# A change to a kernel

A Trainium2 kernel in Tile for eight cores. Each change is traced through the code before it is run; then its result is given, and at the end why.

## The inputs

From the reference program:

~~~python
D_MODEL = 1024
BATCH = 1
SEQ = 512
DEPTH = 2
N_MEM = 256
CONV_CH = D_MODEL // 2
CONV_WIDTH = 31
DIFF_HEADS = 4
DIFF_HEAD_DIM = 64
DIFF_V_DIM = 2 * DIFF_HEAD_DIM
DIFF_QK = DIFF_HEADS * 2 * DIFF_HEAD_DIM
DIFF_WIDTH = DIFF_HEADS * DIFF_V_DIM
IN_COLS = 2 * CONV_CH + 2 * DIFF_QK + DIFF_WIDTH
Q_BLOCK = 128
REL_BUCKETS = 32
REL_MAX_DIST = 128
RWKV_HEAD_DIM = 64
RWKV_HEADS = D_MODEL // RWKV_HEAD_DIM
DECAY_LORA = 64
ICLR_LORA = 64
GATE_LORA = 160
GN_EPS = 64e-5
XATTN_HEADS = 4
XATTN_HEAD_DIM = D_MODEL // XATTN_HEADS
FFN_HIDDEN = 4 * D_MODEL
N_EVEN = (DEPTH + 1) // 2
N_ODD = DEPTH // 2
NORM_EPS = 1e-6
kernel_name = 'hybrid_conv_diffattn_rwkv7_encoder'
~~~

The reference program's inputs, by name, type and shape, before any split over the cores:

~~~text
x: bfloat16 [1, 512, 1024]
mem: bfloat16 [1, 256, 1024]
rel_bias_table: bfloat16 [32, 4]
norm_mix: bfloat16 [2, 1024]
norm_xattn: bfloat16 [2, 1024]
norm_mem: bfloat16 [2, 1024]
norm_ffn: bfloat16 [2, 1024]
norm_final: bfloat16 [1024]
ab_w_in: bfloat16 [1, 1024, 2560]
ab_w_out: bfloat16 [1, 1024, 1024]
conv_w: bfloat16 [1, 31, 512]
conv_b: bfloat16 [1, 512]
conv_ln_g: bfloat16 [1, 512]
conv_ln_b: bfloat16 [1, 512]
diff_lq1: bfloat16 [1, 64]
diff_lk1: bfloat16 [1, 64]
diff_lq2: bfloat16 [1, 64]
diff_lk2: bfloat16 [1, 64]
diff_subln_g: bfloat16 [1, 128]
rwkv_mu: bfloat16 [1, 6, 1024]
rwkv_w_r: bfloat16 [1, 1024, 1024]
rwkv_w_k: bfloat16 [1, 1024, 1024]
rwkv_w_v: bfloat16 [1, 1024, 1024]
rwkv_w_o: bfloat16 [1, 1024, 1024]
rwkv_w0: bfloat16 [1, 2, 1024]
rwkv_w1: bfloat16 [1, 2, 1024, 64]
rwkv_w2: bfloat16 [1, 2, 64, 1024]
rwkv_a0: bfloat16 [1, 2, 1024]
rwkv_a1: bfloat16 [1, 2, 1024, 64]
rwkv_a2: bfloat16 [1, 2, 64, 1024]
rwkv_g1: bfloat16 [1, 1024, 160]
rwkv_g2: bfloat16 [1, 160, 1024]
rwkv_k_k: bfloat16 [1, 1024]
rwkv_k_a: bfloat16 [1, 1024]
rwkv_r_k: bfloat16 [1, 16, 64]
rwkv_ln_g: bfloat16 [1, 1024]
rwkv_ln_b: bfloat16 [1, 1024]
xattn_w_q: bfloat16 [2, 1024, 1024]
xattn_w_kv: bfloat16 [2, 1024, 2048]
xattn_w_o: bfloat16 [2, 1024, 1024]
ffn_w_up: bfloat16 [2, 1024, 4096]
ffn_w_down: bfloat16 [2, 4096, 1024]
~~~

## The kernel

This version passes the check below. Parts that the changes do not touch are left out, as marked.

~~~python
import math
from contextlib import ExitStack
import numpy as np
import concourse.bass as bass
from concourse import mybir
from concourse.kernels.custom_comms import mesh
ALL = ("core_a", "core_b", "hbm")
HEAD = ("core_a", "core_b")
RG = [list(range(8))]
BF = mybir.dt.bfloat16
F16 = mybir.dt.float16
F32 = mybir.dt.float32
ACT = mybir.ActivationFunctionType
OP = mybir.AluOpType
# ... lines 15 to 17 left out
def input_shard_spec():
    return {
        "rel_bias_table": (None, HEAD),
        "conv_w": (None, None, ALL),
        "conv_b": (None, ALL),
# ... lines 23 to 49 left out
def kernel(tc, ins, outs):
    nc = tc.nc
    V, S, G, T, SP = nc.vector, nc.scalar, nc.gpsimd, nc.tensor, nc.sync
# ... lines 53 to 62 left out
    fdram = nc.dram_tensor("relvec", [1, 1024], BF)
    dbgn = []
    def dbg(name, ap):
        if DBG is None:
            return
        d = nc.dram_tensor("dbg_" + name, list(ap.shape), ap.dtype)
        SP.dma_start(out=d[:], in_=ap)
        DBG.append("dbg_" + name)
    def after(dma, inst):
        if inst is not None:
# ... lines 73 to 78 left out
    with (
        tc.sbuf_pool(name="const", bufs=1) as cp,
        tc.sbuf_pool(name="wt", bufs=1) as wp,
        tc.sbuf_pool(name="act", bufs=1) as ap_,
        tc.sbuf_pool(name="tmp", bufs=1) as tp,
        tc.psum_pool(name="ps", bufs=8) as pp,
    ):
        st = ExitStack()
        l0 = st.enter_context(tc.sbuf_pool(name="l0", bufs=1))
        S.preload_act_table_set("natural_log_exp_and_others")
        pid = SP.partition_id()
        pidA = S.partition_id()
        def ps(dtype=F32, name="mm"):
            return pp.tile([128, 512 if dtype == F32 else 1024], dtype, name=name, tag="mm")
# ... lines 93 to 105 stand in the diff
            out=win[:, :, 4:6, :].rearrange("p k a c -> p k (a c)"),
# ... lines 107 to 131 stand in the diff
                SP.dma_start(
# ... lines 133 to 144 stand in the diff
        ones = cp.tile([128, 128], BF, name="ones")
        V.memset(ones[:], 1.0)
        cst = cp.tile([128, 8], F32, name="cst")
        V.memset(cst[:, 0:1], 1e-6)
        V.memset(cst[:, 1:2], 1e-5)
        V.memset(cst[:, 2:3], 64e-5 * RS * RS)
        eps6, eps5, epsg = cst[:, 0:1], cst[:, 1:2], cst[:, 2:3]
        flip = cp.tile([128, 128], BF, name="flip")
        G.memset(flip[:], 1.0)
        G.affine_select(out=flip[:], in_=flip[:], pattern=[[1, 128]], compare_op=OP.is_equal, fill=0.0, base=-127, channel_multiplier=1)
        identh = cp.tile([128, 128], F16, name="identh")
        V.tensor_copy(identh[:], ident[:])
        ident2 = cp.tile([128, 64], BF, name="ident2")
        V.tensor_tensor(out=ident2[:], in0=ident[:, 0:64], in1=ident[:, 64:128], op=OP.add)
        zero = cp.tile([128, 128], BF, name="zero")
        V.memset(zero[:], 0.0)
        gv0 = cp.tile([128, 16], F32, name="gv0")
        gv = cp.tile([128, 128], F32, name="gv")
        gv2 = cp.tile([128, 64], F32, name="gv2")
        t0 = ps(BF)
        T.transpose(t0[:, 0:16], bank0[:], ident[0:16, 0:16])
        V.tensor_copy(gv0[:], t0[:, 0:16])
        def rms(h, goff, name, g=gv):
            sq = tp.tile([128, 8, 64], BF, name="sq")
            S.activation(sq[:], h[:], ACT.Square)
            hg = tp.tile([128, 8, 64], F32, name="hg")
            V.tensor_tensor(out=hg[:], in0=h[:], in1=g[:, goff : goff + 8].unsqueeze(2).to_broadcast([128, 8, 64]), op=OP.mult)
            ss = ps()
            for k in range(8):
                T.matmul(ss[:, 0:64], ones[:], sq[:, k, :], start=(k == 0), stop=(k == 7))
            rs = tp.tile([128, 64], F32, name="rs")
            S.activation(rs[:], ss[:, 0:64], ACT.Ln, scale=1.0 / 1024, bias=eps6)
            S.activation(rs[:], rs[:], ACT.Exp, scale=-0.5)
            hn = tp.tile([128, 8, 64], F16, name="hn")
            V.tensor_tensor(out=hn[:], in0=hg[:], in1=rs[:].unsqueeze(1).to_broadcast([128, 8, 64]), op=OP.mult)
            return hn
        def gather_h(hn, name):
            hall = ap_.tile([128, 8, 512], F16, name="hall", tag="hall")
            mesh.tile_mesh_allgather_device(tc, hall[:], hn[:].rearrange("p k t -> p (k t)"), "R p f -> S p R f", replica_groups=RG)
            return hall[:].rearrange("p r (k t) -> p r k t", k=8)
        def load_big(src, name, inst):
            w = wp.tile([128, 8, 1024], BF, name=name, tag="wbig", bufs=3)
            sv = src.rearrange("(k p) c -> p k c", p=128)
            for q in range(2):
                after(SP.dma_start(out=w[:, 4 * q : 4 * q + 4, :], in_=sv[:, 4 * q : 4 * q + 4, :]), inst)
            return w
        def big(w, *acts):
            o = ps()
            n = 8 * len(acts)
            for d in range(8):
                for i, (a, k) in enumerate((a, k) for a in acts for k in range(8)):
                    T.matmul(o[:, d * 64 : d * 64 + 64], w[:, k, d * 128 : d * 128 + 128], a[:, k, :], start=(i == 0), stop=(i == n - 1))
            return o
        XT = wp.tile([128, 8, 512], BF, name="XT", tag="u8", bufs=3)
        xsq = wp.tile([128, 8, 512], BF, name="xsq", tag="u8", bufs=3)
        for t in range(4):
            t0 = ps(BF)
# ... lines 202 to 284 stand in the diff
            s_ = s4[t]
            mx = l0.tile([128, 1], F32, name="mx", bufs=2)
            V.reduce_max(out=mx[:], in_=s_[:], axis=AX.X)
            V.tensor_scalar(out=mx[:], in0=mx[:], scalar1=-1.0, scalar2=None, op0=OP.mult)
            p_ = l0.tile([128, 512], F16, name="p_", bufs=3)
            sm = l0.tile([128, 1], F32, name="sm", bufs=2)
            S.activation(p_[:], s_[:], ACT.Exp, bias=mx[:], accum_out=sm[:])
# ... lines 292 to 310 stand in the diff
            ev = S.copy if t % 2 else V.tensor_copy
            ev(pT[:, :, t * 128 : t * 128 + 128], tt[:, 0:512].rearrange("p (j q) -> p j q", j=4))
        po = ps()
        for t in range(4):
            tsl = slice(t * 128, t * 128 + 128)
            for j in range(4):
                T.matmul(po[:, tsl], vt[:, j, :], pT[:, j, tsl], start=(j == 0), stop=(j == 3))
        osend = l0.tile([128, 8, 64], F32, name="osend")
        o_i = S.copy(osend[:].rearrange("p s t -> p (s t)"), po[:])
        orx = l0.tile([128, 8, 64], F32, name="orx")
        mesh.tile_mesh_alltoall_device(tc, orx[:], osend[:], replica_groups=RG)
        lam_init = 0.8 - 0.6 * math.exp(0.0)
        lp = l0.tile([128, 2], BF, name="lp", bufs=1)
        V.memset(lp[:], 0.0)
        V.tensor_tensor(out=lp[0:64, 0:1], in0=gv2[0:64, 43:44], in1=gv2[0:64, 44:45], op=OP.mult)
        V.tensor_tensor(out=lp[64:128, 1:2], in0=gv2[64:128, 43:44], in1=gv2[64:128, 44:45], op=OP.mult)
        t0 = ps()
        T.matmul(t0[:, 0:2], ones[:], lp[:], start=True, stop=True)
        le = l0.tile([128, 2], F32, name="le", bufs=1)
        S.activation(le[:], t0[:, 0:2], ACT.Exp)
        nlam = cp.tile([128, 1], F32, name="nlam")
        V.tensor_tensor(out=nlam[:], in0=le[:, 1:2], in1=le[:, 0:1], op=OP.subtract)
        V.tensor_scalar(out=nlam[:], in0=nlam[:], scalar1=-lam_init, scalar2=None, op0=OP.add)
        subg = cp.tile([128, 1], F32, name="subg")
        V.tensor_scalar(out=subg[:], in0=gv2[:, 9:10], scalar1=1.0 - lam_init, scalar2=None, op0=OP.mult)
        hres = ap_.tile([128, 8, 64], F32, name="hres", tag="hres", bufs=2)
        t0 = ps(BF)
        for k in range(8):
            T.transpose(t0[:, k * 64 : k * 64 + 64], xt[:, k * 128 : k * 128 + 128], ident[0:64, 0:64])
        V.tensor_copy(hres[:], t0[:, 0:512].rearrange("p (k t) -> p k t", k=8))
# ... lines 341 to 378 stand in the diff
        T.matmul(oo[:], zero[:], XT[:, 0, :], start=True, stop=False)
        def out_half(ks):
            for d in range(8):
                for a in (mhi, mlo):
# ... lines 383 to 440 stand in the diff
        dq = l0.tile([128, 256], BF, name="dq", bufs=1)
        S.activation(dq[:], dv[:].rearrange("p h t -> p (h t)"), ACT.Square)
        t0 = ps()
        T.matmul(t0[:, 0:256], ones[:], dq[:], start=True, stop=True)
        dr = l0.tile([128, 256], F32, name="dr", bufs=1)
        S.activation(dr[:], t0[:, 0:256], ACT.Ln, scale=1.0 / 128, bias=eps6)
        S.activation(dr[:], dr[:], ACT.Exp, scale=-0.5)
        V.scalar_tensor_tensor(
            out=mixf[:, 4:8, :], in0=dv[:], scalar=subg[:], in1=dr[:].rearrange("p (h t) -> p h t", h=4), op0=OP.mult, op1=OP.mult
        )
        S.copy(mhi[:, 4:8, :], mixf[:, 4:8, :])
        V.tensor_tensor(out=mlo[:, 4:8, :], in0=mixf[:, 4:8, :], in1=mhi[:, 4:8, :], op=OP.subtract)
        wq = load_big(ins["xattn_w_q"][0], "wq0", c_i)
        wo = load_big(ins["xattn_w_o"][0], "wo0", or_i)
        def load_ffn(l, inst):
            wu = wp.tile([128, 8, 512], BF, name="wup")
            after(SP.dma_start(out=wu[:], in_=ins["ffn_w_up"][l].rearrange("(k p) c -> p k c", p=128)), inst)
            wd = wp.tile([128, 4, 1024], BF, name="wdn")
            after(SP.dma_start(out=wd[:], in_=ins["ffn_w_down"][l].rearrange("(k p) c -> p k c", p=128)), inst)
            wup.append(wu)
            wdn.append(wd)
        wup, wdn = [], []
        load_ffn(0, or_i)
        def residual(o, h):
            h2 = ap_.tile([128, 8, 64], F32, name="hres", tag="hres", bufs=2)
            V.tensor_tensor(out=h2[:], in0=o[:].rearrange("p (k t) -> p k t", k=8), in1=h[:], op=OP.add)
            return h2
        def xattn(l, h, wq, wo):
            hg = tp.tile([128, 8, 64], F32, name="hg")
            V.tensor_tensor(out=hg[:], in0=h[:], in1=gv[:, 16 + 8 * l : 24 + 8 * l].unsqueeze(2).to_broadcast([128, 8, 64]), op=OP.mult)
            hi = tp.tile([128, 8, 64], F16, name="hi")
            S.copy(hi[:], hg[:])
            lo = tp.tile([128, 8, 64], F16, name="lo")
            V.tensor_tensor(out=lo[:], in0=hg[:], in1=hi[:], op=OP.subtract)
            sq = tp.tile([128, 8, 64], BF, name="sq")
            S.activation(sq[:], h[:], ACT.Square)
            q_ = big(wq, hi, lo)
            ss = ps()
            for e in range(2):
                for k in range(8):
                    T.matmul(ss[64 * e : 64 * e + 64, 0:1], sq[:, k, :], ones[:, 0:1], start=(k == 0), stop=(k == 7))
            rs = tp.tile([128, 2], F32, name="rsc")
            S.activation(rs[:, 0:1], ss[:, 0:1], ACT.Ln, scale=1.0 / 1024, bias=eps6)
            S.activation(rs[:, 0:1], rs[:, 0:1], ACT.Exp, scale=-0.5)
            V.tensor_scalar(out=rs[:, 1:2], in0=rs[:, 0:1], scalar1=-1.0, scalar2=None, op0=OP.mult)
            qx = tp.tile([128, 8, 64], F16, name="qx")
            S.activation(qx[:].rearrange("p k t -> p (k t)"), q_[:], ACT.Copy, scale=1.0 / 16)
            ql = tp.tile([128, 8, 64], F16, name="ql")
            V.scalar_tensor_tensor(out=ql[:].rearrange("p k t -> p (k t)"), in0=q_[:], scalar=1.0 / 16, in1=qx[:].rearrange("p k t -> p (k t)"), op0=OP.mult, op1=OP.subtract)
            kva = KV[l]
            s_ = ps()
            for h_ in range(4):
                o_ = s_[64 * (h_ // 2) : 64 * (h_ // 2) + 64, 256 * (h_ % 2) : 256 * (h_ % 2) + 256]
                kts = (2 * h_, 2 * h_ + 1)
                prods = [(qx[:, t, :], kva[:, t, 0:256]) for t in kts] + [(qx[:, t, :], kva[:, t, 512:768]) for t in kts] + [(ql[:, t, :], kva[:, t, 0:256]) for t in kts]
# ... lines 496 to 504 left out
            for s in range(2):
                S.activation(p_[:, 256 * s : 256 * s + 256], s_[:, 256 * s : 256 * s + 256], ACT.Exp, scale=rs[:, 0:1], bias=mx[:, s : s + 1], accum_out=sm[:, s : s + 1])
                V.reciprocal(sm[:, s : s + 1], sm[:, s : s + 1])
                V.tensor_scalar(out=p_[:, 256 * s : 256 * s + 256], in0=p_[:, 256 * s : 256 * s + 256], scalar1=sm[:, s : s + 1], scalar2=None, op0=OP.mult)
                for j in range(2):
                    T.transpose(tt[:, (2 * s + j) * 128 : (2 * s + j) * 128 + 128], p_[:, 256 * s + 128 * j : 256 * s + 128 * j + 128], identh[:])
            V.tensor_copy(pt[:].rearrange("p s j q -> p (s j q)"), tt[:, 0:512])
            po = ps()
            for h_ in range(4):
                for i in range(2):
                    kt = 2 * h_ + i
                    for j in range(2):
                        T.matmul(
                            po[:, kt * 64 : kt * 64 + 64],
                            kva[:, kt, 256 + 128 * j : 384 + 128 * j],
# ... lines 520 to 524 left out
            S.copy(ox[:].rearrange("p k t -> p (k t)"), po[:])
            return residual(big(wo, ox), h)
        def ffn(l, h):
# ... lines 528 to 532 left out
            first = None
            for m in range(4):
# ... lines 535 to 538 left out
                r_i = S.activation(rl[:], o[:], ACT.Relu, scale=0.125)
                first = first or r_i
# ... lines 541 to 543 left out
            for d in range(8):
# ... lines 545 to 547 left out
                ev = S.copy if d % 2 else V.tensor_copy
                ev(fs[:, :, d, :], o[:].rearrange("p (s t) -> p s t", s=8))
                if d % 4 == 3:
                    mesh.tile_mesh_alltoall_device(tc, fr[:, d // 4], fs[:, :, d - 3 : d + 1, :].rearrange("p s d t -> p s (d t)"), replica_groups=RG)
            o = ps()
            for q in range(2):
                for r in range(8):
                    last = T.matmul(o[:, 256 * q : 256 * q + 256], i64[:], fr[:, q, r, :], start=(r == 0), stop=(r == 7))
            h = residual(o, h)
            sf.close()
            return h, first
        out_half(range(4, 8))
        T.matmul(oo[:], zero[:], XT[:, 0, :], start=False, stop=True)
# ... lines 561 to 563 left out
        i64 = cp.tile([128, 128], F16, name="i64")
        V.tensor_scalar(out=i64[:], in0=ident[:], scalar1=64.0, scalar2=None, op0=OP.mult)
        masks = cp.tile([128, 4, 128], BF, name="masks")
        G.dma_start(out=masks[:], in_=msk_d.rearrange("p (m c) -> p m c", m=4))
        bones = cp.tile([128, 128], BF, name="bones")
# ... lines 569 to 571 left out
        nidh = cp.tile([128, 128], F16, name="nidh")
        V.tensor_scalar(out=nidh[:], in0=ident[:], scalar1=-1.0, scalar2=None, op0=OP.mult)
        cent = cp.tile([128, 128], F16, name="cent")
        V.scalar_tensor_tensor(out=cent[:], in0=bones[:], scalar=-1.0 / 64, in1=ident[:], op0=OP.mult, op1=OP.add)
        bank3 = cp.tile([128, 128], BF, name="bank3")
        G.memset(bank3[:], 0.0)
# ... lines 578 to 587 left out
        ):
            after(SP.dma_start(out=bank3[a:b, :], in_=src), u_i)
        t0 = ps(BF)
        T.transpose(t0[:, 0:128], bank3[:], ident[:])
        gv3 = cp.tile([128, 128], F32, name="gv3")
        V.tensor_copy(gv3[:], t0[:, 0:128])
        h2 = xattn(0, h1, wq, wo)
        gather_kv(1)
# ... lines 596 to 598 left out
        if "h3x" in ins:
            h3 = ap_.tile([128, 8, 64], F32, name="hres", tag="hres", bufs=2)
            h3b = tp.tile([128, 8, 64], BF, name="h3b")
            acc = None
            for q in range(3):
                SP.dma_start(out=h3b[:], in_=ins["h3x"][q])
                if q == 0:
                    V.tensor_copy(h3[:], h3b[:])
                else:
                    V.tensor_tensor(out=h3[:], in0=h3[:], in1=h3b[:], op=OP.add)
        wr_ = ins["rwkv_w_r"][0], ins["rwkv_w_k"][0], ins["rwkv_w_v"][0]
        wraw = wp.tile([128, 8, 484], BF, name="wraw", tag="u8", bufs=3)
        G.memset(wraw[:, :, 384:484], 0.0)
        for i in range(3):
            after(SP.dma_start(out=wraw[:, :, i * 128 : i * 128 + 128], in_=wr_[i].rearrange("(k p) c -> p k c", p=128)), or_i)
        for i, nm in enumerate(("rwkv_w1", "rwkv_a1")):
            src = ins[nm][0].rearrange("z (k p) c -> p z k c", p=128)[:, bass.ds(pid // 4, 1), :, bass.ds((pid % 4) * 16, 16)]
            after(SP.dma_start(out=wraw[:, :, 384 + 32 * i : 400 + 32 * i].unsqueeze(1), in_=src), or_i)
        g1v = ins["rwkv_g1"][0].rearrange("(k p) c -> p k c", p=128)
        after(SP.dma_start(out=wraw[:, :, 448:464], in_=g1v[:, :, bass.ds(pid * 16, 16)]), or_i)
        after(SP.dma_start(out=wraw[:, :, 480:484], in_=g1v[:, :, bass.ds(pid * 4 + 128, 4)]), or_i)
        wB = wp.tile([128, 8, 484], F16, name="wB", tag="u8", bufs=3)
        wA = wp.tile([128, 8, 484], F16, name="wA", tag="u8", bufs=3)
        muh = cp.tile([128, 48], F32, name="muh")
        muc = cp.tile([128, 48], F32, name="muc")
        G.tensor_scalar(out=muh[:], in0=gv3[:, 72:120], scalar1=0.5, scalar2=None, op0=OP.mult)
        G.tensor_scalar(out=muc[:], in0=gv3[:, 72:120], scalar1=-1.0, scalar2=1.0, op0=OP.mult, op1=OP.add)
        for lo, hi, mi in ((128, 256, 2), (384, 416, 1), (416, 448, 4), (448, 484, 5), (0, 128, 0), (256, 384, 3)):
            for w_, m_, e_ in ((wB, muh, V), (wA, muc, G)):
                e_.tensor_tensor(
                    out=w_[:, :, lo:hi], in0=wraw[:, :, lo:hi], in1=m_[:, 8 * mi : 8 * mi + 8].unsqueeze(2).to_broadcast([128, 8, hi - lo]), op=OP.mult
                )
        lw2 = wp.tile([128, 2, 128], BF, name="lw2")
        lg2 = wp.tile([128, 2, 128], BF, name="lg2")
        G.memset(lg2[:, 1, :], 0.0)
        for i, nm in enumerate(("rwkv_w2", "rwkv_a2")):
            after(SP.dma_start(out=lw2[:, i, :], in_=ins[nm][0].rearrange("z r c -> (z r) c")), or_i)
        after(SP.dma_start(out=lg2[:, 0, :], in_=ins["rwkv_g2"][0, 0:128, :]), or_i)
        for r in range(8):
            after(SP.dma_start(out=lg2[16 * r : 16 * r + 4, 1, :], in_=ins["rwkv_g2"][0, 128 + 4 * r : 132 + 4 * r, :]), or_i)
        w_o = load_big(ins["rwkv_w_o"][0], "w_o", last1)
        wq1 = load_big(ins["xattn_w_q"][1], "wq1", last1)
# ... lines 641 to 644 left out
        hs = wp.tile([128, 8, 8, 64], F16, name="hs", tag="u8", bufs=3)
        V.tensor_tensor(out=hs[:, 1:8, :, 0:1], in0=HN[:, 0:7, :, 63:64], in1=HN[:, 1:8, :, 1:2], op=OP.add)
        V.tensor_copy(hs[:, 0, :, 0:1], HN[:, 0, :, 1:2])
        V.tensor_tensor(out=hs[:, 0:7, :, 63:64], in0=HN[:, 0:7, :, 62:63], in1=HN[:, 1:8, :, 0:1], op=OP.add)
        V.tensor_copy(hs[:, 7, :, 63:64], HN[:, 7, :, 62:63])
        for k in range(8):
            V.tensor_tensor(out=hs[:, :, k, 1:63], in0=HN[:, :, k, 0:62], in1=HN[:, :, k, 2:64], op=OP.add)
# ... lines 652 to 660 left out
        S.activation(kq[:], kp[:], ACT.Square, scale=gv3[:, 4:5])
        kT_ = rp_.tile([128, 512], F16, name="kT_")
        k_i = S.copy(kT_[:], kp[:])
        load_ffn(1, k_i)
        wo1 = load_big(ins["xattn_w_o"][1], "wo1", k_i)
        kk = rp_.tile([128, 512], F32, name="kk", tag="f512", bufs=5)
        V.tensor_scalar(out=kk[:], in0=kp[:], scalar1=gv3[:, 4:5], scalar2=None, op0=OP.mult)
        pl = shifted(384, 100)
        t0 = ps()
        T.matmul(t0[:], bones[:], kq[:], start=True, stop=True)
        kr = rp_.tile([128, 512], F32, name="kr", tag="f512", bufs=5)
        V.tensor_scalar(out=kr[:], in0=t0[:], scalar1=1e-24, scalar2=None, op0=OP.max)
        S.activation(kr[:], kr[:], ACT.Ln)
        kr_i = S.activation(kr[:], kr[:], ACT.Exp, scale=-0.5)
        kkn = rp_.tile([128, 512], F16, name="kkn")
        V.tensor_tensor(out=kkn[:], in0=kk[:], in1=kr[:], op=OP.mult)
        lsc = cp.tile([128, 1], F32, name="lsc")
        G.memset(lsc[:], 0.5)
        G.memset(lsc[0:32, :], 1.0)
# ... lines 680 to 682 left out
        tn = S.activation(lsg[0:100, :], pl[0:100, :], ACT.Tanh, scale=lsc[0:100, :])
        after(tn, ld)
        lor = rp_.tile([16, 4, 512], F16, name="lor", tag="a4")
        G.memset(lor[:, 3, :], 0.0)
        V.tensor_copy(lor[:, 1, :], pl[32:48, :])
        V.tensor_copy(lor[:, 0, :], lsg[0:16, :])
        V.tensor_scalar(out=lor[:, 2, :], in0=lsg[64:80, :], scalar1=0.5, scalar2=0.5, op0=OP.mult, op1=OP.add)
        V.tensor_scalar(out=lor[0:4, 3, :], in0=lsg[96:100, :], scalar1=0.5, scalar2=0.5, op0=OP.mult, op1=OP.add)
# ... lines 691 to 698 left out
        t0 = ps(F16)
# ... lines 700 to 704 left out
        V.tensor_scalar(out=nw0[:], in0=gv3[:, 0:4], scalar1=0.5, scalar2=None, op0=OP.mult)
        rk16 = cp.tile([128, 1], F32, name="rk16")
        V.tensor_scalar(out=rk16[:], in0=gv3[:, 6:7], scalar1=1.0 / RS, scalar2=None, op0=OP.mult)
        oka = cp.tile([128, 1], F32, name="oka")
        V.tensor_scalar(out=oka[:], in0=gv3[:, 5:6], scalar1=-1.0, scalar2=1.0, op0=OP.mult, op1=OP.add)
# ... lines 710 to 779 left out
        ks = rp_.tile([128, 512], F32, name="ks", tag="f512", bufs=5)
        G.tensor_tensor(out=ks[:], in0=kd[:, 0, :], in1=kd[:, 1, :], op=OP.add)
        V.scalar_tensor_tensor(out=bo[:], in0=rS[:], scalar=rk16[:], in1=ks[:], op0=OP.mult, op1=OP.mult)
        t0 = ps()
        T.matmul(t0[:], bones[:], bo[:], start=True, stop=True)
        bon = rp_.tile([128, 512], F16, name="bon")
        V.tensor_tensor(out=bon[:], in0=t0[:], in1=vT[:], op=OP.mult)
# ... lines 787 to 851 left out
        py = pp.tile([128, 512], F32, name="py", tag="mm")
# ... lines 853 to 925 left out
        t0 = ps()
# ... lines 927 to 931 left out
        V.scalar_tensor_tensor(out=yc[:], in0=pyc[:], scalar=gv3[:, 7:8], in1=yr[:], op0=OP.mult, op1=OP.mult)
        V.scalar_tensor_tensor(out=yc[:], in0=yc[:], scalar=gv3[:, 8:9], in1=bon[:], op0=OP.add, op1=OP.add)
        ysend = rp_.tile([128, 8, 64], F16, name="ysend")
        V.tensor_tensor(out=ysend[:].rearrange("p s t -> p (s t)"), in0=yc[:], in1=gt[:], op=OP.mult)
# ... lines 936 to 945 left out
        t0 = ps(F16)
# ... lines 947 to 952 left out
        SP.dma_start(out=outs[0].rearrange("o (r p) f -> p (o r) f", p=64), in_=fin[:])
~~~

## The check

Each version is built for the chip and then run in the instruction-level simulator with its race detector on. The run must end, and the outputs must be finite and agree with the reference within bounds. A version can fail by a data race, a semaphore race, a deadlock, NaN or inf, wrong values, a read of memory that it has not written, or a refusal by the build. The simulator fills memory that was never written with NaN and refuses most reads of bytes that still belong to an earlier tile. Tile gives a tile its slot at its first write; tiles of one tag take their slots in the order in which the code first writes them, while other ready work may be reordered; a deadlock over slots is found when the kernel is built. The race detector takes semaphore waits and drains, with what follows from them, as order. Queue order serves between TensorE's matmuls and transposes, except in the row-tile case below; on another engine it does not order a compute instruction's write after an earlier compute instruction's read, whatever the distance. It also counts as data races, when nothing orders them, two engines on one PSUM bank and 32-partition quadrant, reads included; two matmuls from different row tiles of one tiling mode into one bank and quadrant; and two Pool instructions in which different Q7 cores both read or both write the same 16 partitions, the cores being counted from each operand's start partition. A wait on an engine's compute instruction covers its earlier compute instructions. Most reads of SBUF or PSUM bytes last written under another tensor's name are refused, padding included.

## Change 1, to the kernel above

~~~diff
--- before.py
+++ after.py
@@ -93,13 +93,13 @@
         xf = wp.tile([128, 4, 1024], BF, name="xf", tag="u8", bufs=3)
         xv = ins["x"][0].rearrange("(t p) d -> p t d", p=128)
         bank0 = cp.tile([16, 128], BF, name="bank0")
-        S.dma_start(out=bank0[:], in_=ins["norm_mix"].rearrange("l (k p) -> (l k) p", p=128))
+        G.dma_start(out=bank0[:], in_=ins["norm_mix"].rearrange("l (k p) -> (l k) p", p=128))
         for t in range(4):
             (SP if t % 2 == 0 else S).dma_start(out=xf[:, t, :], in_=xv[:, t, :])
         win = l0.tile([128, 8, 6, 64], BF, name="win", tag="win")
         w_in = ins["ab_w_in"][0]
         w4 = w_in[:, 0:2048].rearrange("(k p) (g c) -> p k g c", p=128, g=4)
-        for g in (2, 3, 0, 1):
+        for g in (0, 1, 2, 3):
             e_, p_id = (SP, pid) if g % 2 == 0 else (S, pidA)
             e_.dma_start(out=win[:, :, g, :], in_=w4[:, :, g, bass.ds(p_id * 64, 64)])
         SP.dma_start(
@@ -107,25 +107,21 @@
             in_=w_in[:, 2048:2560].rearrange("(k p) (h c) -> p k h c", p=128, c=128)[:, :, bass.ds(pid // 2, 1), :],
         )
         tabT = l0.tile([32, 1], BF, name="tabT")
-        SP.dma_start(out=tabT[:], in_=ins["rel_bias_table"][:])
         ohs = l0.tile([32, 1024], BF, name="ohs", tag="t2", bufs=2)
+        bank2 = cp.tile([128, 128], BF, name="bank2")
+        bank = cp.tile([128, 128], BF, name="bank")
+        V.memset(bank2[:], 0.0)
+        V.memset(bank[:], 0.0)
+        cw = ins["conv_w"][0]
         G.dma_start(out=ohs[:], in_=oh_d[:])
-        bank2 = cp.tile([128, 128], BF, name="bank2")
-        G.memset(bank2[:], 0.0)
-        cw = ins["conv_w"][0]
-        SP.dma_start(out=bank2[10:25, :].rearrange("j (two c) -> j two c", two=2), in_=cw[0:30, :].rearrange("(j two) c -> j two c", two=2))
-        SP.dma_start(out=bank2[25:26, 0:64], in_=cw[30:31, :])
-        SP.dma_start(out=bank2[42:43, 0:64], in_=ins["conv_b"][:])
-        SP.dma_start(out=bank2[26:34, 0:64], in_=ins["conv_ln_g"].rearrange("o (r c) -> (o r) c", c=64))
-        SP.dma_start(out=bank2[34:42, 0:64], in_=ins["conv_ln_b"].rearrange("o (r c) -> (o r) c", c=64))
-        SP.dma_start(out=bank2[43:44, 0:64], in_=ins["diff_lq1"][:])
-        SP.dma_start(out=bank2[43:44, 64:128], in_=ins["diff_lq2"][:])
-        SP.dma_start(out=bank2[44:45, 0:64], in_=ins["diff_lk1"][:])
-        SP.dma_start(out=bank2[44:45, 64:128], in_=ins["diff_lk2"][:])
-        SP.dma_start(out=bank2[9:10, :], in_=ins["diff_subln_g"][:])
-        bank = cp.tile([128, 128], BF, name="bank")
-        G.memset(bank[:], 0.0)
+        G.dma_start(out=tabT[:], in_=ins["rel_bias_table"][:])
+        G.dma_start(out=bank2[10:25, :].rearrange("j (two c) -> j two c", two=2), in_=cw[0:30, :].rearrange("(j two) c -> j two c", two=2))
+        G.dma_start(out=bank2[25:26, 0:64], in_=cw[30:31, :])
+        memt = ap_.tile([128, 2, 1024], BF, name="memt", tag="kva")
+        S.dma_start(out=memt[:], in_=ins["mem"][0].rearrange("(j p) d -> p j d", p=128))
         SP.dma_start(out=bank[32:48, :], in_=ins["norm_mem"].rearrange("l (k p) -> (l k) p", p=128))
+        SP.dma_start(out=bank[16:32, :], in_=ins["norm_xattn"].rearrange("l (k p) -> (l k) p", p=128))
+        SP.dma_start(out=bank[48:64, :], in_=ins["norm_ffn"].rearrange("l (k p) -> (l k) p", p=128))
         wkv = ap_.tile([128, 2, 8, 2, 128], BF, name="wkv", tag="hall")
         def load_wkv(l):
             for q in range(2):
@@ -133,12 +129,19 @@
                     out=wkv[:, l, :, q, :],
                     in_=ins["xattn_w_kv"][l][:, q * 1024 : q * 1024 + 1024].rearrange("(k p) c -> p k c", p=128)[:, :, bass.ds(pid * 128, 128)],
                 )
+        for e in range(2):
+            SP.dma_start(out=bank2[42:43, 64 * e : 64 * e + 64], in_=ins["conv_b"][:])
         load_wkv(0)
-        SP.dma_start(out=bank[16:32, :], in_=ins["norm_xattn"].rearrange("l (k p) -> (l k) p", p=128))
-        SP.dma_start(out=bank[48:64, :], in_=ins["norm_ffn"].rearrange("l (k p) -> (l k) p", p=128))
-        load_wkv(1)
+        SP.dma_start(out=bank2[26:30, :], in_=ins["conv_ln_g"].rearrange("o (k p) -> (o k) p", p=128))
+        SP.dma_start(out=bank2[30:34, :], in_=ins["conv_ln_b"].rearrange("o (k p) -> (o k) p", p=128))
+        SP.dma_start(out=bank2[43:44, 0:64], in_=ins["diff_lq1"][:])
+        SP.dma_start(out=bank2[43:44, 64:128], in_=ins["diff_lq2"][:])
+        SP.dma_start(out=bank2[44:45, 0:64], in_=ins["diff_lk1"][:])
+        SP.dma_start(out=bank2[44:45, 64:128], in_=ins["diff_lk2"][:])
+        SP.dma_start(out=bank2[9:10, :], in_=ins["diff_subln_g"][:])
         xt = l0.tile([64, 1024], BF, name="xt", tag="t2", bufs=2)
         SP.dma_start(out=xt[:], in_=ins["x"][0, bass.ds(pid * 64, 64), :])
+        load_wkv(1)
         ident = cp.tile([128, 128], BF, name="ident")
         G.memset(ident[:], 1.0)
         G.affine_select(out=ident[:], in_=ident[:], pattern=[[-1, 128]], compare_op=OP.is_equal, fill=0.0, base=0, channel_multiplier=1)
@@ -202,83 +205,161 @@
             for k in range(8):
                 T.transpose(t0[:, k * 128 : k * 128 + 128], xf[:, t, k * 128 : k * 128 + 128], ident[:])
             (S.copy if t % 2 else V.tensor_copy)(XT[:, :, t * 128 : t * 128 + 128], t0[:].rearrange("p (k t) -> p k t", k=8))
+        fsb = l0.tile([1, 1024], BF, name="fsb", tag="fsb")
+        for q in range(2):
+            t0 = ps()
+            T.matmul(t0[0:1, :], tabT[:], ohs[:, q * 512 : q * 512 + 512], start=True, stop=True)
+            S.copy(fsb[:, q * 512 : q * 512 + 512], t0[0:1, :])
+        SP.dma_start(out=fdram[:], in_=fsb[:])
+        strip = l0.tile([128, 896], BF, name="strip")
+        fap = bass.AP(fdram, 0, [[1, 128], [1, 896]])
+        SP.dma_start(out=strip[:], in_=fap)
         whi = l0.tile([128, 3, 8, 128], F16, name="whi", tag="whi")
         wlo = l0.tile([128, 3, 8, 128], F16, name="wlo", tag="wlo")
-        for g in (1, 0, 2):
+        def prep(g, e_):
             wf = l0.tile([128, 8, 128], F32, name="wf", tag="wf", bufs=2)
-            (V if g == 1 else G).tensor_tensor(
+            e_.tensor_tensor(
                 out=wf[:],
                 in0=win[:, :, 2 * g : 2 * g + 2, :].rearrange("p k a c -> p k (a c)"),
                 in1=gv0[:, 0:8].unsqueeze(2).to_broadcast([128, 8, 128]),
                 op=OP.mult,
             )
             S.copy(whi[:, g], wf[:])
+            return wf
+        def prep_lo(g, wf):
             V.tensor_tensor(out=wlo[:, g], in0=wf[:], in1=whi[:, g], op=OP.subtract)
-            if g == 1:
-                for k in range(8):
-                    if k % 2:
-                        S.activation(xsq[:, k, :], XT[:, k, :], ACT.Square)
-                    else:
-                        V.tensor_tensor(out=xsq[:, k, :], in0=XT[:, k, :], in1=XT[:, k, :], op=OP.mult)
-        def proj0(g):
-            o = ps()
+        def xsquare(ks, e_):
+            for k in ks:
+                if e_ is S:
+                    S.activation(xsq[:, k, :], XT[:, k, :], ACT.Square)
+                else:
+                    e_.tensor_tensor(out=xsq[:, k, :], in0=XT[:, k, :], in1=XT[:, k, :], op=OP.mult)
+        def proj_part(o, w, g, first, last):
             for k in range(8):
-                T.matmul(o[:], whi[:, g, k, :], XT[:, k, :], start=(k == 0), stop=False)
-            for k in range(8):
-                T.matmul(o[:], wlo[:, g, k, :], XT[:, k, :], start=False, stop=(k == 7))
-            return o
-        pqk = proj0(1)
+                T.matmul(o[:], w[:, g, k, :], XT[:, k, :], start=(first and k == 0), stop=(last and k == 7))
+        wf0 = prep(0, V)
+        xsquare((4, 5, 6, 7), G)
+        wf1 = prep(1, V)
+        prep_lo(0, wf0)
+        xsquare((2, 3), S)
+        xsquare((0, 1), V)
+        prep_lo(1, wf1)
+        wf2 = prep(2, G)
+        prep_lo(2, wf2)
+        pu = ps()
+        proj_part(pu, whi, 0, True, False)
+        proj_part(pu, wlo, 0, False, True)
         t0 = ps()
         for k in range(8):
             T.matmul(t0[:], ones[:], xsq[:, k, :], start=(k == 0), stop=(k == 7))
         R0 = l0.tile([128, 512], F32, name="R0")
         S.activation(R0[:], t0[:], ACT.Ln, scale=1.0 / 1024, bias=eps6)
         S.activation(R0[:], R0[:], ACT.Exp, scale=-0.5)
-        fsb = l0.tile([1, 1024], BF, name="fsb", tag="t2", bufs=2)
-        for q in range(2):
-            t0 = ps()
-            T.matmul(t0[0:1, :], tabT[:], ohs[:, q * 512 : q * 512 + 512], start=True, stop=True)
-            V.tensor_copy(fsb[:, q * 512 : q * 512 + 512], t0[0:1, :])
-        SP.dma_start(out=fdram[:], in_=fsb[:])
-        strip = l0.tile([128, 896], BF, name="strip")
-        fap = bass.AP(fdram, 0, [[1, 128], [1, 896]])
-        SP.dma_start(out=strip[:], in_=fap)
-        qT = l0.tile([64, 512], F16, name="qT")
-        kT = l0.tile([64, 512], F16, name="kT")
-        V.scalar_tensor_tensor(out=qT[:], in0=pqk[0:64, :], scalar=0.125, in1=R0[0:64, :], op0=OP.mult, op1=OP.mult)
-        V.tensor_tensor(out=kT[:], in0=pqk[64:128, :], in1=R0[64:128, :], op=OP.mult)
-        pu = proj0(0)
+        pqk = ps()
+        proj_part(pqk, whi, 1, True, False)
+        proj_part(pqk, wlo, 1, False, True)
         ug = l0.tile([128, 512], F32, name="ug", tag="f2", bufs=3)
         u_i = V.tensor_tensor(out=ug[:], in0=pu[:], in1=R0[:], op=OP.mult)
         w_out = load_big(ins["ab_w_out"][0], "w_out", u_i)
         sg = l0.tile([64, 512], F32, name="sg", tag="f2", bufs=3)
         S.activation(sg[:], ug[64:128, :], ACT.Exp, scale=-1.0)
-        G.tensor_scalar(out=sg[:], in0=sg[:], scalar1=1e18, scalar2=None, op0=OP.min)
+        V.tensor_scalar(out=sg[:], in0=sg[:], scalar1=1e18, scalar2=None, op0=OP.min)
         S.activation(sg[:], sg[:], ACT.Ln, bias=1.0)
         S.activation(sg[:], sg[:], ACT.Exp, scale=-1.0)
+        qT = l0.tile([64, 512], F16, name="qT")
+        kT = l0.tile([64, 512], F16, name="kT")
+        V.scalar_tensor_tensor(out=qT[:], in0=pqk[0:64, :], scalar=0.125, in1=R0[0:64, :], op0=OP.mult, op1=OP.mult)
+        V.tensor_tensor(out=kT[:], in0=pqk[64:128, :], in1=R0[64:128, :], op=OP.mult)
+        t0 = ps(BF)
+        T.transpose(t0[:, 0:128], bank2[:], ident[:])
+        V.tensor_copy(gv2[:], t0[:, 0:64])
+        cdiag = l0.tile([128, 16, 2, 64], BF, name="cdiag")
+        for e in range(2):
+            G.tensor_tensor(
+                out=cdiag[:, :, e, :],
+                in0=ident2[:].unsqueeze(1).to_broadcast([128, 16, 64]),
+                in1=gv2[:, 10:26].unsqueeze(2).to_broadcast([128, 16, 64]),
+                op=OP.mult,
+            )
+        up = l0.tile([128, 544], F16, name="up")
+        G.memset(up[:], 0.0)
+        V.tensor_tensor(out=up[0:64, 15:527], in0=ug[0:64, :], in1=sg[:], op=OP.mult)
+        V.tensor_tensor(out=up[64:128, 14:526], in0=ug[0:64, :], in1=sg[:], op=OP.mult)
         s4 = []
         for t in range(4):
             s_ = ps()
             T.matmul(s_[:], qT[:, t * 128 : t * 128 + 128], kT[:], start=True, stop=False)
             T.matmul(s_[:], flip[:], strip[:, 384 - 128 * t : 896 - 128 * t], start=False, stop=True)
             s4.append(s_)
-        pv = proj0(2)
+        pc = ps()
+        for j in range(16):
+            T.matmul(pc[:], cdiag[:, j].rearrange("p e c -> p (e c)"), up[:, 2 * j : 2 * j + 512], start=(j == 0), stop=(j == 15))
+        csend = l0.tile([128, 8, 64], F32, name="csend")
+        S.activation(csend[:].rearrange("p s t -> p (s t)"), pc[:], ACT.Identity, bias=gv2[:, 42:43])
+        crx = l0.tile([128, 8, 64], F32, name="crx")
+        mesh.tile_mesh_alltoall_device(tc, crx[:], csend[:], replica_groups=RG)
+        pv = ps()
+        proj_part(pv, whi, 2, True, False)
+        proj_part(pv, wlo, 2, False, True)
+        vf = l0.tile([128, 512], F16, name="vf", tag="fsb")
+        V.tensor_tensor(out=vf[:], in0=pv[:], in1=R0[:], op=OP.mult)
+        t0 = ps(F16)
+        for j in range(4):
+            T.transpose(t0[:, j * 128 : j * 128 + 128], vf[:, j * 128 : j * 128 + 128], identh[:])
+        vt = l0.tile([128, 4, 128], F16, name="vt")
+        V.tensor_copy(vt[:].rearrange("p t c -> p (t c)"), t0[:, 0:512])
         t0 = ps(BF)
-        T.transpose(t0[:, 0:128], bank2[:], ident[:])
-        V.tensor_copy(gv2[:], t0[:, 0:64])
-        cdiag = l0.tile([128, 16, 64], BF, name="cdiag")
-        G.tensor_tensor(
-            out=cdiag[:],
-            in0=ident2[:].unsqueeze(1).to_broadcast([128, 16, 64]),
-            in1=gv2[:, 10:26].unsqueeze(2).to_broadcast([128, 16, 64]),
-            op=OP.mult,
-        )
-        up = l0.tile([128, 544], F16, name="up")
-        G.memset(up[:], 0.0)
-        V.tensor_tensor(out=up[0:64, 15:527], in0=ug[0:64, :], in1=sg[:], op=OP.mult)
-        V.tensor_tensor(out=up[64:128, 14:526], in0=ug[0:64, :], in1=sg[:], op=OP.mult)
-        vf = l0.tile([128, 512], F16, name="vf", tag="t2", bufs=2)
-        V.tensor_tensor(out=vf[:], in0=pv[:], in1=R0[:], op=OP.mult)
+        T.transpose(t0[:, 0:128], bank[:], ident[:])
+        V.tensor_copy(gv[:], t0[:, 0:128])
+        mem8 = wp.tile([128, 2, 8, 256], BF, name="mem8", tag="u8", bufs=3)
+        memT, msq = mem8[:, 0], mem8[:, 1]
+        for j in range(2):
+            t0 = ps(BF)
+            for k in range(8):
+                T.transpose(t0[:, k * 128 : k * 128 + 128], memt[:, j, k * 128 : k * 128 + 128], ident[:])
+            S.copy(memT[:, :, j * 128 : j * 128 + 128], t0[:].rearrange("p (k t) -> p k t", k=8))
+        V.tensor_tensor(out=msq, in0=memT, in1=memT, op=OP.mult)
+        t1 = ps()
+        for k in range(8):
+            T.matmul(t1[:, 0:256], ones[:], msq[:, k, :], start=(k == 0), stop=(k == 7))
+        for j in range(2):
+            for k in range(8):
+                T.matmul(t1[:, 256 + j : 257 + j], msq[:, k, j * 128 : j * 128 + 128], ones[:, 0:1], start=(k == 0), stop=(k == 7))
+        mrow = l0.tile([128, 258], F32, name="mrow")
+        S.activation(mrow[:], t1[:, 0:258], ACT.Ln, scale=1.0 / 1024, bias=eps6)
+        S.activation(mrow[:], mrow[:], ACT.Exp, scale=-0.5)
+        KV, KVS = [], []
+        def gather_kv(l):
+            kva = ap_.tile([128, 8, 768], F16, name="kva")
+            mesh.tile_mesh_allgather_device(tc, kva[:], KVS[l][:], "R p f -> S p R f", replica_groups=RG)
+            KV.append(kva)
+        def kv_weights(l):
+            gm_ = gv[:, 32 + 8 * l : 40 + 8 * l].unsqueeze(2).to_broadcast([128, 8, 128])
+            kf = l0.tile([128, 8, 128], F32, name="kf", tag="wf", bufs=2)
+            G.tensor_tensor(out=kf[:], in0=wkv[:, l, :, 0, :], in1=gm_, op=OP.mult)
+            kw = l0.tile([128, 3, 8, 128], F16, name="kw", tag="kw")
+            S.copy(kw[:, 0], kf[:])
+            V.tensor_tensor(out=kw[:, 1], in0=kf[:], in1=kw[:, 0], op=OP.subtract)
+            G.tensor_tensor(out=kw[:, 2], in0=wkv[:, l, :, 1, :], in1=gm_, op=OP.mult)
+            return kw
+        def kv_block(l, kw):
+            pk = ps()
+            for i in range(2):
+                for k in range(8):
+                    T.matmul(pk[:, 0:256], kw[:, i, k, :], memT[:, k, :], start=(i + k == 0), stop=(i + k == 8))
+            for j in range(2):
+                for k in range(8):
+                    T.matmul(pk[:, 256 + j * 128 : 384 + j * 128], memT[:, k, j * 128 : j * 128 + 128], kw[:, 2, k, :], start=(k == 0), stop=(k == 7))
+            kvs = ap_.tile([128, 768], F16, name="kvs", tag="kvs", bufs=2)
+            kx = l0.tile([128, 256], F32, name="kx")
+            V.tensor_tensor(out=kx[:], in0=pk[:, 0:256], in1=mrow[:, 0:256], op=OP.mult)
+            S.copy(kvs[:, 0:256], kx[:])
+            V.tensor_tensor(out=kvs[:, 512:768], in0=kx[:], in1=kvs[:, 0:256], op=OP.subtract)
+            for j in range(2):
+                S.activation(kvs[:, 256 + 128 * j : 384 + 128 * j], pk[:, 256 + j * 128 : 384 + j * 128], ACT.Copy, scale=mrow[:, 256 + j : 257 + j])
+            KVS.append(kvs)
+        kv_block(0, kv_weights(0))
+        gather_kv(0)
         pT = l0.tile([128, 4, 512], F16, name="pT", tag="wf", bufs=2)
         P4 = []
         for t in range(4):
@@ -292,19 +373,6 @@
             V.reciprocal(sm[:], sm[:])
             V.tensor_scalar(out=p_[:], in0=p_[:], scalar1=sm[:], scalar2=None, op0=OP.mult)
             P4.append(p_)
-            if t == 0:
-                pc = ps()
-                for j in range(16):
-                    T.matmul(pc[0:64, :], cdiag[:, j, :], up[:, 2 * j : 2 * j + 512], start=(j == 0), stop=(j == 15))
-                csend = l0.tile([64, 8, 64], F32, name="csend")
-                S.activation(csend[:].rearrange("p s t -> p (s t)"), pc[0:64, :], ACT.Identity, bias=gv2[0:64, 42:43])
-                crx = l0.tile([64, 8, 64], F32, name="crx")
-                mesh.tile_mesh_alltoall_device(tc, crx[:], csend[:], replica_groups=RG)
-                t0 = ps(F16)
-                for j in range(4):
-                    T.transpose(t0[:, j * 128 : j * 128 + 128], vf[:, j * 128 : j * 128 + 128], identh[:])
-                vt = l0.tile([128, 4, 128], F16, name="vt")
-                V.tensor_copy(vt[:].rearrange("p t c -> p (t c)"), t0[:, 0:512])
             tt = ps(F16)
             for j in range(4):
                 T.transpose(tt[:, j * 128 : j * 128 + 128], p_[:, j * 128 : j * 128 + 128], identh[:])
@@ -341,38 +409,36 @@
         mixf = l0.tile([128, 8, 64], F32, name="mixf")
         mhi = l0.tile([128, 8, 64], F16, name="mhi")
         mlo = l0.tile([128, 8, 64], F16, name="mlo")
-        crh = l0.tile([64, 8, 64], F16, name="crh")
-        c_i = V.tensor_copy(crh[:], crx[:])
+        xr = l0.tile([128, 4, 64], F32, name="xr")
+        cv_ = crx[:].rearrange("p (k e) t -> p k e t", e=2)
+        V.tensor_copy(xr[0:64], cv_[0:64, :, 0, :])
+        c_i = G.tensor_copy(xr[64:128], cv_[64:128, :, 1, :])
+        xh = l0.tile([128, 4, 64], F16, name="xh")
+        S.copy(xh[:], xr[:])
         t0 = ps()
-        for k in range(8):
-            T.matmul(t0[0:64, 0:64], ones[0:64, 0:64], crh[:, k, :], start=(k == 0), stop=(k == 7))
-        cmu = l0.tile([64, 64], F32, name="cmu", bufs=1)
-        V.tensor_scalar(out=cmu[:], in0=t0[0:64, 0:64], scalar1=-1.0 / 512, scalar2=None, op0=OP.mult)
-        xc = l0.tile([64, 8, 64], F32, name="xc", tag="f2", bufs=3)
-        V.tensor_tensor(out=xc[:], in0=crx[:], in1=cmu[:].unsqueeze(1).to_broadcast([64, 8, 64]), op=OP.add)
-        xq = l0.tile([64, 8, 64], BF, name="xq", bufs=1)
+        for k in range(4):
+            T.matmul(t0[:, 0:64], ones[:], xh[:, k, :], start=(k == 0), stop=(k == 3))
+        cmu = l0.tile([128, 64], F32, name="cmu", bufs=1)
+        V.tensor_scalar(out=cmu[:], in0=t0[:, 0:64], scalar1=-1.0 / 512, scalar2=None, op0=OP.mult)
+        xc = l0.tile([128, 4, 64], F32, name="xc")
+        V.tensor_tensor(out=xc[:], in0=xr[:], in1=cmu[:].unsqueeze(1).to_broadcast([128, 4, 64]), op=OP.add)
+        xq = l0.tile([128, 4, 64], BF, name="xq", bufs=1)
         S.activation(xq[:], xc[:], ACT.Square)
         t0 = ps()
-        for k in range(8):
-            T.matmul(t0[0:64, 0:64], ones[0:64, 0:64], xq[:, k, :], start=(k == 0), stop=(k == 7))
-        crs = l0.tile([64, 64], F32, name="crs", bufs=1)
-        S.activation(crs[:], t0[0:64, 0:64], ACT.Ln, scale=1.0 / 512, bias=eps5[0:64, :])
+        for k in range(4):
+            T.matmul(t0[:, 0:64], ones[:], xq[:, k, :], start=(k == 0), stop=(k == 3))
+        V.tensor_tensor(out=xc[:], in0=xc[:], in1=gv2[:, 26:30].unsqueeze(2).to_broadcast([128, 4, 64]), op=OP.mult)
+        crs = l0.tile([128, 64], F32, name="crs", bufs=1)
+        S.activation(crs[:], t0[:, 0:64], ACT.Ln, scale=1.0 / 512, bias=eps5)
         S.activation(crs[:], crs[:], ACT.Exp, scale=-0.5)
-        V.tensor_tensor(out=xc[:], in0=xc[:], in1=crs[:].unsqueeze(1).to_broadcast([64, 8, 64]), op=OP.mult)
-        V.tensor_tensor(out=xc[:], in0=xc[:], in1=gv2[0:64, 26:34].unsqueeze(2).to_broadcast([64, 8, 64]), op=OP.mult)
-        V.tensor_tensor(out=xc[:], in0=xc[:], in1=gv2[0:64, 34:42].unsqueeze(2).to_broadcast([64, 8, 64]), op=OP.add)
-        xs = l0.tile([64, 8, 64], F32, name="xs", tag="f2", bufs=3)
+        V.tensor_tensor(out=xc[:], in0=xc[:], in1=crs[:].unsqueeze(1).to_broadcast([128, 4, 64]), op=OP.mult)
+        V.tensor_tensor(out=xc[:], in0=xc[:], in1=gv2[:, 30:34].unsqueeze(2).to_broadcast([128, 4, 64]), op=OP.add)
+        xs = l0.tile([128, 4, 64], F32, name="xs")
         S.activation(xs[:], xc[:], ACT.Exp, scale=-1.0)
         V.tensor_scalar(out=xs[:], in0=xs[:], scalar1=1e18, scalar2=None, op0=OP.min)
         S.activation(xs[:], xs[:], ACT.Ln, bias=1.0)
         S.activation(xs[:], xs[:], ACT.Exp, scale=-1.0)
-        for e in range(2):
-            V.tensor_tensor(
-                out=mixf[64 * e : 64 * e + 64, 0:4, :],
-                in0=xc[:].rearrange("p (k e) t -> p k e t", e=2)[:, :, e, :],
-                in1=xs[:].rearrange("p (k e) t -> p k e t", e=2)[:, :, e, :],
-                op=OP.mult,
-            )
+        V.tensor_tensor(out=mixf[:, 0:4, :], in0=xc[:], in1=xs[:], op=OP.mult)
         S.copy(mhi[:, 0:4, :], mixf[:, 0:4, :])
         V.tensor_tensor(out=mlo[:, 0:4, :], in0=mixf[:, 0:4, :], in1=mhi[:, 0:4, :], op=OP.subtract)
         oo = ps()
@@ -383,58 +449,7 @@
                     for k in ks:
                         T.matmul(oo[:, d * 64 : d * 64 + 64], w_out[:, k, d * 128 : d * 128 + 128], a[:, k, :], start=False, stop=False)
         out_half(range(4))
-        t0 = ps(BF)
-        T.transpose(t0[:, 0:128], bank[:], ident[:])
-        V.tensor_copy(gv[:], t0[:, 0:128])
-        memt = l0.tile([128, 2, 1024], BF, name="memt", tag="win")
-        S.dma_start(out=memt[:], in_=ins["mem"][0].rearrange("(j p) d -> p j d", p=128))
-        mem8 = wp.tile([128, 2, 8, 256], BF, name="mem8", tag="u8", bufs=3)
-        memT, msq = mem8[:, 0], mem8[:, 1]
-        for j in range(2):
-            t0 = ps(BF)
-            for k in range(8):
-                T.transpose(t0[:, k * 128 : k * 128 + 128], memt[:, j, k * 128 : k * 128 + 128], ident[:])
-            S.copy(memT[:, :, j * 128 : j * 128 + 128], t0[:].rearrange("p (k t) -> p k t", k=8))
-        G.tensor_tensor(out=msq, in0=memT, in1=memT, op=OP.mult)
-        t1 = ps()
-        for k in range(8):
-            T.matmul(t1[:, 0:256], ones[:], msq[:, k, :], start=(k == 0), stop=(k == 7))
-        for j in range(2):
-            for k in range(8):
-                T.matmul(t1[:, 256 + j : 257 + j], msq[:, k, j * 128 : j * 128 + 128], ones[:, 0:1], start=(k == 0), stop=(k == 7))
-        mrow = l0.tile([128, 258], F32, name="mrow")
-        S.activation(mrow[:], t1[:, 0:258], ACT.Ln, scale=1.0 / 1024, bias=eps6)
-        S.activation(mrow[:], mrow[:], ACT.Exp, scale=-0.5)
-        KV, KVS = [], []
-        def gather_kv(l):
-            kva = ap_.tile([128, 8, 768], F16, name="kva")
-            mesh.tile_mesh_allgather_device(tc, kva[:], KVS[l][:], "R p f -> S p R f", replica_groups=RG)
-            KV.append(kva)
-        for l in range(2):
-            gm_ = gv[:, 32 + 8 * l : 40 + 8 * l].unsqueeze(2).to_broadcast([128, 8, 128])
-            kf = l0.tile([128, 8, 128], F32, name="kf", tag="wf", bufs=2)
-            G.tensor_tensor(out=kf[:], in0=wkv[:, l, :, 0, :], in1=gm_, op=OP.mult)
-            kw = l0.tile([128, 3, 8, 128], F16, name="kw", tag="whi")
-            S.copy(kw[:, 0], kf[:])
-            V.tensor_tensor(out=kw[:, 1], in0=kf[:], in1=kw[:, 0], op=OP.subtract)
-            G.tensor_tensor(out=kw[:, 2], in0=wkv[:, l, :, 1, :], in1=gm_, op=OP.mult)
-            pk = ps()
-            for i in range(2):
-                for k in range(8):
-                    T.matmul(pk[:, 0:256], kw[:, i, k, :], memT[:, k, :], start=(i + k == 0), stop=(i + k == 8))
-            for j in range(2):
-                for k in range(8):
-                    T.matmul(pk[:, 256 + j * 128 : 384 + j * 128], memT[:, k, j * 128 : j * 128 + 128], kw[:, 2, k, :], start=(k == 0), stop=(k == 7))
-            kvs = ap_.tile([128, 768], F16, name="kvs", tag="kvs", bufs=2)
-            kx = l0.tile([128, 256], F32, name="kx")
-            V.tensor_tensor(out=kx[:], in0=pk[:, 0:256], in1=mrow[:, 0:256], op=OP.mult)
-            S.copy(kvs[:, 0:256], kx[:])
-            V.tensor_tensor(out=kvs[:, 512:768], in0=kx[:], in1=kvs[:, 0:256], op=OP.subtract)
-            for j in range(2):
-                S.activation(kvs[:, 256 + 128 * j : 384 + 128 * j], pk[:, 256 + j * 128 : 384 + j * 128], ACT.Copy, scale=mrow[:, 256 + j : 257 + j])
-            KVS.append(kvs)
-            if l == 0:
-                gather_kv(0)
+        kv_block(1, kv_weights(1))
         dv = l0.tile([128, 4, 64], F32, name="dv", bufs=1)
         ov = orx[:].rearrange("p (h c) t -> p h c t", c=2)
         or_i = V.scalar_tensor_tensor(out=dv[:], in0=ov[:, :, 1, :], scalar=nlam[:], in1=ov[:, :, 0, :], op0=OP.mult, op1=OP.add)
~~~

### Trace

1. The hunks in order.
 - Loads: `bank0` and `tabT` move to the Pool queue; `bank` and `bank2` memsets move to VectorE; `memt` loads early into the `ap_` pool, tag "kva"; `conv_b` is loaded twice, into row 42; `conv_ln_g`/`conv_ln_b` become rows 26:30 and 30:34.
 - Projections: `prep`, `prep_lo`, `xsquare` and `proj_part` replace a loop; `fsb` and `vf` get tag "fsb".
 - Convolution: `cdiag` doubles, and `pc`, `csend` and `crx` span 128 partitions. The memory block moves up, and `kw` gets its own tag "kw".
 - Layer norm: `xr`, `xh`, `xc`, `xq`, `xs` are 128 partitions by 4 columns. `kv_block(1, ...)` follows `out_half(range(4))`.

2. Does the doubled convolution give both halves the right value? `cdiag[:, j]` is 2x64 columns, each half the same `ident2` times `gv2[:, 10:26]`. For j=0 the moving slice is `up[:, 0:512]`, for j=7 it is 14:526, for j=15 it is 30:542, inside 544. Row 25 of `bank2` has its upper half zeroed by `V.memset(bank2[:], 0.0)`, so tap 31 is zero. Output partitions c and 64+c are equal, and the bias column 42 is filled for both halves by the loop over e. It closes.

3. Does the layer norm pair channels with parameters? Source r=2k+e holds channels 64r..64r+63. `cv_[0:64, :, 0, :]` and `cv_[64:128, :, 1, :]` put channel 128k+64e+c on partition 64e+c, column k. `gv2[:, 26:30]` is loaded with p=128, giving channel 128k+p. For k=0, e=1, c=5 both are channel 69; for k=3, e=1, c=63 both are 511. The sum over 128 partitions and four columns covers 512, matching the divisor. `mixf[:, 0:4, :]` keeps that layout.

4. Is the split copy into `xr` legal and ordered? VectorE writes partitions 0:64 and Pool writes 64:128, SBUF to SBUF; `S.copy(xh[:], xr[:])` reads both, a tracked dependency. No other printed Pool compute instruction touches `xr` or `crx`. `c_i` is now a Pool instruction and only gates `wq0`.

5. Can "wf", two slots, lock? The first writes are wf0, wf1, wf2, kf0, `pT`, kf1. wf2 needs wf0, whose last reader `prep_lo(0, wf0)` stands before `prep(2, G)`; kf0 needs wf1, read last in `prep_lo(1, wf1)`; `pT` needs wf2, read by `prep_lo(2, wf2)` earlier. kf1 can take kf0's slot after `kw[:, 1]` is made. No reader waits on a later tile.

6. Does `memt` in "kva" meet the gathered `kva`? `memt` is read by transposes, all before `gather_kv(0)` in code; `kva` gets the slot after that release. Could a peer's remote write land sooner? The second gather already reuses this single slot after `xattn(0, ...)`, and the handshake is inside `mesh`, not printed; nothing here shows it missing. "u8": mem8 takes the slot of `xf`, whose transposes are earlier. "fsb": `vf` waits for the store of `fsb`.

7. PSUM: eight slots. Four `s4` tiles stay live while `pc`, `pv`, `t0`, `t1` and `pk` come and go; each is evacuated without needing a later bank. In `pk`, `i + k == 8` holds only at i=1, k=7, so that group closes before the column groups start. `pu` and `pqk` each open with one start, on banks of their own.

8. Is there space? New in bytes per partition: `cdiag` +2048, "kw" 3·8·128·2 = 6144, "fsb" 2048, `xr` 1024, `xh` 512, `xc` and `xs` 1024 each out of "f2"; `crh` −1024 and `xq` −512. "f2" still asks for three slots. Growth is 12288, which calls for a total.

9. The `l0` pool after the change: win 6144, tabT 32, t2 4096, fsb 2048, strip 1792, whi and wlo 12288, wf 8192, R0 2048, f2 6144, qT and kT 2048, cdiag 4096, up 1088, csend and crx 4096, vt 1024, mrow 1056, kw 6144, kx 1024, p_ 3072, mx and sm 128, osend and orx 4096, lp and le 64, mixf/mhi/mlo 4096, norm tiles 4608, dv/dq/dr 2560. Sum 81984.

10. Pools open around it. `wp`: wbig 3·16384, u8 3·8192, wup and wdn 16384, lw2 and lg2 1024, together 91136. `ap_`, on the printed tiles: hall 8192, kva 12288, kvs 3072, hres 4096, together 27648. `cp`: the printed tiles come to about 6400. `tp`: printed sq, hg, rs, hn, hi, lo, rsc, qx, ql are 8480; `p_`, `pt` and `ox` of `xattn` are used in print but created in omitted lines, near 3072 more if two bytes an element.

11. Total on printed tiles: 81984 + 91136 + 27648 + 6400 + 8480 = 215648, and about 218700 with the three. The Trainium skill on SBUF gives 224 KiB active per partition less 16 KiB descriptor scratch, about 208 KiB or 212992. Before the change the same sum is about 206400, which fits. The printed part alone is over by about 2650, the fuller sum by about 5700. Should the builder give "f2" only the two slots it uses, the fuller sum is still over by some 3700. What remains open is whether that scratch is withheld in full here.

12. Weighing: the arithmetic, slot order and channel layout of the new code close. The space total does not: growth of 12288 exceeds the roughly 6600 that was free. That would be met first, at the build, on every schedule. The forecast is a refusal for lack of SBUF, with doubt over the exact limit.

Verdict before the run: the build refuses it (chance of passing: 36 in 100).

### Result

The version was refused by the build.

~~~text
ValueError: Not enough space for pool "l0" with 80.0625 kb per partition, max_allocated=0 in MemoryType.SB. There was 72.21875 kb per partition left
Pool allocated at kernel.py:87
~~~

## Trying a fix

Steps 9 to 12 found this fault. Step 9's 81984 bytes are the message's 80.0625 kb for "l0"; 72.21875 kb, 73952 bytes, were left, so a repair must supply 8032. `kw` can reuse "win", dead after `prep(2, G)`, and `xc` and `xs` the "f2" slots.

~~~diff
--- before.py
+++ after.py
@@ -338,5 +338,5 @@
             kf = l0.tile([128, 8, 128], F32, name="kf", tag="wf", bufs=2)
             G.tensor_tensor(out=kf[:], in0=wkv[:, l, :, 0, :], in1=gm_, op=OP.mult)
-            kw = l0.tile([128, 3, 8, 128], F16, name="kw", tag="kw")
+            kw = l0.tile([128, 3, 8, 128], F16, name="kw", tag="win")
             S.copy(kw[:, 0], kf[:])
             V.tensor_tensor(out=kw[:, 1], in0=kf[:], in1=kw[:, 0], op=OP.subtract)
@@ -421,5 +421,5 @@
         cmu = l0.tile([128, 64], F32, name="cmu", bufs=1)
         V.tensor_scalar(out=cmu[:], in0=t0[:, 0:64], scalar1=-1.0 / 512, scalar2=None, op0=OP.mult)
-        xc = l0.tile([128, 4, 64], F32, name="xc")
+        xc = l0.tile([128, 4, 64], F32, name="xc", tag="f2", bufs=3)
         V.tensor_tensor(out=xc[:], in0=xr[:], in1=cmu[:].unsqueeze(1).to_broadcast([128, 4, 64]), op=OP.add)
         xq = l0.tile([128, 4, 64], BF, name="xq", bufs=1)
@@ -434,5 +434,5 @@
         V.tensor_tensor(out=xc[:], in0=xc[:], in1=crs[:].unsqueeze(1).to_broadcast([128, 4, 64]), op=OP.mult)
         V.tensor_tensor(out=xc[:], in0=xc[:], in1=gv2[:, 30:34].unsqueeze(2).to_broadcast([128, 4, 64]), op=OP.add)
-        xs = l0.tile([128, 4, 64], F32, name="xs")
+        xs = l0.tile([128, 4, 64], F32, name="xs", tag="f2", bufs=3)
         S.activation(xs[:], xc[:], ACT.Exp, scale=-1.0)
         V.tensor_scalar(out=xs[:], in0=xs[:], scalar1=1e18, scalar2=None, op0=OP.min)
~~~

Sharing "win" saves 6144 bytes and "f2" 2048, so "l0" asks 73792 of 73952 and 160 remain. `win` is last read in `prep(2, G)`, before the first `kw`; `ug` and `sg` are last read before `xc` and `xs`, so no slot cycle forms. The risks are a nested allocation that needs more than 160 bytes, and a race behind the refusal, with `memt` under the remotely written `kva` or in the new Pool copy. A pass is likelier than not. Chance of passing: 70 in 100.

The patched version passed the check.

The run confirms that saving 8192 bytes lets "l0" fit and that no slot deadlock or race lay behind the refusal; the patched version was not run on a chip. The patch cures the fault. `kw` now waits for `win`, and `xs` for a freed "f2" slot. "whi" was another place for `kw`, since `proj_part(pv, whi, 2, True, False)` stands earlier. No hunk was tested alone.

## Why change 1 failed

The rule comes from the code and the message: without `offset=`, a pool's size is the sum over its tags of slots times the largest padded tile, and it must fit in what the pools open around it leave. Before the change, "l0" came to 69,696 bytes with 4,256 to spare. Sharing protected it there: `kw` lay in "whi", and `xc` and `xs` in "f2".

On a chip. The build refuses this version, so no program exists and nothing reaches a chip.

The trace in hindsight. The forecast was right. Steps 8 and 9 decided it: the growth of 12,288 is right, and the sum of 81,984 matches the message to the byte.

Step 11 is false, as a measure of the shortfall, at "the fuller sum by about 5700" and at "still over by some 3700": the shortfall is 8,032, and with "f2" at two slots it would be 5,984. Step 12 is false at "the roughly 6600 that was free": 4,256 was free. Step 10 rested on left-out lines for `p_`, `pt` and `ox` of `xattn`, and step 11 on an assumed limit.

The refusal settles the doubt over "f2", which is counted with three slots, and whether the total fits; the exact limit stays unprinted. The patched version passed, which bears out for the check what steps 2 to 7 conclude about layout, order and slots.

To carry over. When a change enlarges tiles, gives them new tags or takes them out of shared ones, sum the net growth per partition of that pool, and of the pools open around it, in bytes and compare it with the slack the passing version had, since a few kilobytes decide it.
